# A change to a kernel

A Trainium2 kernel in Tile. Each change is traced through the code before it is run; then its result is given, and at the end why.

## The inputs

From the reference program:

~~~python
D_MODEL = 1024
BATCH = 1
SEQ = 512
DEPTH = 1
DEC_BATCH = 1
DEC_SEQ = 32
PAST_LEN = 256
CHUNK = 64
PLE_DIM = 256
EPS = 1e-6
NEG_INF = -1e30
N_HEADS_A = 16
HEAD_DIM_A = 64
ATT_WIDTH = N_HEADS_A * HEAD_DIM_A
LEFT_CHUNKS = 8
ATT_PAST = LEFT_CHUNKS * CHUNK
BAND = ATT_PAST + CHUNK
REL_CLIP = 128
SSM_EXPAND = 2
D_INNER = SSM_EXPAND * D_MODEL
SSM_HEAD_DIM = 64
N_HEADS_S = D_INNER // SSM_HEAD_DIM
N_GROUPS = 4
HEADS_PER_GROUP = N_HEADS_S // N_GROUPS
D_STATE = 128
SSM_CONV = 4
CONV_DIM = D_INNER + 2 * N_GROUPS * D_STATE
D_FF = 3 * D_MODEL
FFN_CONV = 3
IN_SIZES = (ATT_WIDTH, ATT_WIDTH, ATT_WIDTH, D_INNER, CONV_DIM, N_HEADS_S, 2 * D_MODEL)
N_IN = 3 * ATT_WIDTH + D_INNER + CONV_DIM + N_HEADS_S + 2 * D_MODEL
kernel_name = 'hybrid_streaming_band_attn_ssd_convffn_step'
~~~

The reference program's inputs, by name, type and shape:

~~~text
x_prompt: float32 [1, 512, 1024]
x_sample: float32 [1, 32, 1024]
cache_k: float32 [1, 1, 256, 16, 64]
cache_v: float32 [1, 1, 256, 16, 64]
state_ssm: float32 [1, 1, 32, 64, 128]
state_conv_ssm: float32 [1, 1, 3, 3072]
state_conv_ffn: float32 [1, 1, 2, 6144]
p_prompt: float32 [1, 1, 512, 256]
p_sample: float32 [1, 1, 32, 256]
g_mix: float32 [1, 1024]
w_in: float32 [1, 1024, 10272]
b_gate: float32 [1, 2048]
g_q: float32 [1, 64]
g_k: float32 [1, 64]
rel_bias: float32 [1, 16, 257]
conv_ssm_w: float32 [1, 4, 3072]
conv_ssm_b: float32 [1, 3072]
dt_bias: float32 [1, 32]
a_log: float32 [1, 32]
d_skip: float32 [1, 32]
g_ssm: float32 [1, 2048]
w_proj_a: float32 [1, 1024, 1024]
w_proj_b: float32 [1, 2048, 1024]
w_out: float32 [1, 1024, 1024]
g_ffn: float32 [1, 1024]
w_up: float32 [1, 1024, 6144]
ffn_conv_w: float32 [1, 3, 6144]
ffn_conv_b: float32 [1, 6144]
w_down: float32 [1, 3072, 1024]
g_ple: float32 [1, 1024]
w_ple_gate: float32 [1, 1024, 1024]
w_ple: float32 [1, 256, 1024]
~~~

## The kernel

This version passes the check below. Parts that the changes do not touch are left out, as marked.

~~~python
from collections import deque
from contextlib import ExitStack
import concourse.bass as bass
import concourse.tile as tile
from concourse import mybir
from concourse._compat import with_exitstack
from concourse.masks import make_identity
F32 = mybir.dt.float32
F32R = mybir.dt.float32r
AF = mybir.ActivationFunctionType
ALU = mybir.AluOpType
MUL, ADD, SUB, MAX, MIN = ALU.mult, ALU.add, ALU.subtract, ALU.max, ALU.min
D = 1024
SEQ = 512
SMP = 32
T = SEQ + SMP
HALF = T // 2
KD = 8
PAST = 256
NKS = PAST + SMP
NPAIR = 8
NG = 4
DFF = 3072
CONV = 3072
PLE = 256
EPS = 1e-6
NEG = -1e30
EROW = 640
XW = 3 + SEQ + 3 + SMP
UW = 2 + SEQ + 2 + SMP
C_Z, C_XS, C_B, C_C, C_DT, C_G = 3072, 5120, 7168, 7680, 8192, 8224
def dense_steps():
    def proj(g):
        return [("xbc", "B", g), ("xbc", "C", g)] + [("xbc", "x", i) for i in range(4 * g, 4 * g + 4)]
    def z(g):
        return [("z", i) for i in range(4 * g, 4 * g + 4)]
    def qkv(m):
        return [("qk", m, 0), ("qk", m, 1), ("v", m)]
# ... lines 39 to 48 left out
    def up(t):
        return [(n, i) for i in range(8 * t, 8 * t + 8) for n in ("ug", "uv")]
    def down(t):
        return [("down", t, m) for m in range(8)]
# ... lines 53 to 86 left out
def unit_order():
    return [u for st in dense_steps() for u in units_of(st)]
V_GMIX, V_GSSM, V_GFFN, V_GPLE = 0, 8, 24, 32
V_BG = 40
V_GQ, V_GK = 56, 57
V_DSK = 58
V_CW, V_CB = 74, 74 + 96
V_FW, V_FB = 194, 194 + 144
V_N = 386
@with_exitstack
def trunk(ctx: ExitStack, tc: tile.TileContext, a):
    nc = tc.nc
    V, S, G = nc.vector, nc.scalar, nc.gpsimd
    last_pe = [None]
    class Ordered:
        def _pin(self, ins):
            if last_pe[0] is not None:
                tc.add_manual_dep(ins.ins, last_pe[0].ins.name, ORDER, reason="order")
            last_pe[0] = ins
            return ins
        def matmul(self, *args, **kw):
            return self._pin(nc.tensor.matmul(*args, **kw))
        def transpose(self, *args, **kw):
            return self._pin(nc.tensor.transpose(*args, **kw))
    PE = Ordered()
    order = unit_order()
    LE = "natural_log_exp_and_others"
    ORDER = mybir.DependencyInfo(mybir.DependencyClass.NoSync, mybir.DependencyReason.DATA)
    const = ctx.enter_context(tc.tile_pool(name="const", bufs=1))
    wp = ctx.enter_context(tc.tile_pool(name="wp", bufs=1))
    ep = ctx.enter_context(tc.tile_pool(name="ep", bufs=1))
    pp = ctx.enter_context(tc.tile_pool(name="pp", bufs=1, space=bass.MemoryType.PSUM))
    dram = ctx.enter_context(tc.tile_pool(name="dram", bufs=1, space=bass.MemoryType.DRAM))
    tp = ctx.enter_context(tc.tile_pool(name="tp", bufs=1))
    sp_stack = ExitStack()
    pools = {"sp": sp_stack.enter_context(tc.tile_pool(name="sp", bufs=1))}
    free_slots = deque((tp, i) for i in range(32))
    qkv_slots = deque((tp, i) for i in range(32, 41))
    at_slots = deque()
    held = {}
    def slot(dt=F32, name="t", src=None):
        src = free_slots if src is None else src
        pool, i = src.popleft()
        t = pool.tile([128, T], dt, tag=f"t{i}", name=name, bufs=1)
        held[id(t)] = (t, pool, i, src)
        return t
    def done(*ts):
        for t in ts:
            _, pool, i, src = held.pop(id(t))
            src.append((pool, i))
    def eslot(name="e", dt=F32):
        return ep.tile([128, XW], dt, tag="e", name=name, bufs=6)
    def dps(name="dps"):
        return pp.tile([128, 2, 512], F32, tag="d", name=name, bufs=2)
    def sps(name="sps"):
        return pp.tile([128, 512], F32, tag="s", name=name, bufs=4)
    def spt(shape, tag, bufs):
        return pools["sp"].tile(shape, F32, tag=tag, name=tag, bufs=bufs)
    def h2(ap):
        return ap.rearrange("p (h f) -> p h f", f=HALF)
    def pv(ps, p0=0, p1=128):
        return ps[p0:p1, :, :HALF]
    def big(name):
        return const.tile([128, T], F32, tag=name, name=name)
    S.preload_act_table_set(LE)
    vec = const.tile([128, V_N], F32, name="vec")
    xt = []
    def load_x(k):
        t = slot(name="xin", src=qkv_slots)
        nc.sync.dma_start(t, a["xT"][:, k, :])
        xt.append(t)
    nc.sync.dma_start(vec[:, 0:V_BG], a["vec"][:, 0:V_BG])
    load_x(0)
    r0 = wp.tile([128, 2, 1024], F32, tag="wr", name="wr", bufs=2)
# ... lines 161 to 171 left out
    ctx_s = const.tile([128, 24, 3], F32, name="ctx_s")
    nc.sync.dma_start(ctx_s, a["ctx_s"])
    hb = const.tile([128, 2, 32], F32, name="hb")
    ctx_f = const.tile([128, 48, 2], F32, name="ctx_f")
    cso = const.tile([128, 24, 6], F32, name="cso")
    cfo = const.tile([128, 48, 4], F32, name="cfo")
# ... lines 178 to 187 left out
    PF = 1
    def load(j):
        if 2 * j < len(order) and j not in raws:
            r = wp.tile([128, 2, 1024], F32, tag="wr", name="wr", bufs=2)
            nc.sync.dma_start(r, a["w"][j])
            raws[j] = r
    def prep(u):
# ... lines 195 to 198 left out
        hi = wp.tile([128, 1024], F32R, tag="wh", name="wh", bufs=2)
        lo = wp.tile([128, 1024], F32R, tag="wl", name="wl", bufs=2)
# ... lines 201 to 205 left out
        eng.tensor_tensor(lo, r, hi.bitcast(F32), op=SUB)
        load(u // 2 + 1)
    def prep_part(u, r, c0, c1):
        hi, lo = ready[u]
        S.copy(hi[:, c0:c1], r[:, c0:c1])
        V.tensor_tensor(lo[:, c0:c1], r[:, c0:c1], hi[:, c0:c1].bitcast(F32), op=SUB)
    pos = [0]
    def next_unit(kind, k0, c0):
        u = pos[0]
        assert order[u] == (kind, k0, c0), (order[u], kind, k0, c0)
        pos[0] += 1
        for i in range(u, u + PF + 1):
            prep(i)
        used.add(u)
        return ready.pop(u)
    def mm3(ps, wh, wl, ah, al, first, last):
        for n, (w, x) in enumerate(((wh, ah), (wh, al), (wl, ah))):
            for h in range(2):
                PE.matmul(
                    ps[:, h, :HALF],
                    lhsT=w,
                    rhs=x[:, h * HALF : (h + 1) * HALF],
                    start=first and n == 0,
                    stop=last and n == 2,
                )
# ... lines 231 to 233 left out
    class Dense:
        def __init__(self):
            self.steps = dense_steps()
            self.i = 0
            self.count = 0
            self.cur = None
            self.later = []
# ... lines 241 to 278 left out
        def start(self):
# ... lines 280 to 292 left out
            dt_product()
        def run(self, n):
            for _ in range(n):
                self.chunk()
        def until(self, st):
            e = self.steps.index(st)
            while self.i <= e:
                self.chunk()
        def defer(self, n, fn):
            self.later.append((self.count + n, fn))
    dense = Dense()
    def split(x):
        hi, lo = slot(F32R, "hi"), slot(F32R, "lo")
        S.copy(hi, x)
        V.tensor_tensor(lo, x, hi.bitcast(F32), op=SUB)
        return hi, lo
    def split_g(x, g):
        hi, lo = slot(F32R, "hi"), slot(F32R, "lo")
        S.activation(hi, x, AF.Copy, scale=g)
        V.scalar_tensor_tensor(lo, x, g, hi.bitcast(F32), op0=MUL, op1=SUB)
        return hi, lo
    def add_sq(acc, x, first, eng):
        if first:
            S.activation(acc, x, AF.Square)
        else:
            q = eslot("sq")
            S.activation(q[:, :T], x, AF.Square)
            eng.tensor_tensor(acc, acc, q[:, :T], op=ADD)
    def rstd_of(dst, acc, scale, after=None):
        pre = S.preload_act_table_set(LE) if after else None
        if after:
            tc.add_manual_dep(pre.ins, after[-1].ins.name, ORDER, reason="table")
        for h in range(2):
            sl = slice(h * HALF, (h + 1) * HALF)
            ps = sps("rps")
            mm = PE.matmul(ps[:, :HALF], lhsT=ones, rhs=acc[:, sl], start=True, stop=True)
            ln = S.activation(dst[:, sl], ps[:, :HALF], AF.Ln, bias=eps, scale=scale)
            if pre is not None:
                tc.add_manual_dep(ln.ins, pre.ins.name, ORDER, reason="table")
        S.activation(dst, dst, AF.Exp, scale=-0.5)
    hx = []
    acc = big("acc")
    rw = [prep(u) for u in range(2)]
    for k in range(KD):
        hx.append(split_g(xt[k], vec[:, V_GMIX + k : V_GMIX + k + 1]))
        if k < 2:
            for u in range(2):
                prep_part(u, rw[u], (0, 256)[k], (256, 1024)[k])
    load(1)
    nc.sync.dma_start(hb, a["hb"].unsqueeze(0).to_broadcast([128, 2, 32]))
    nc.sync.dma_start(ctx_f, a["ctx_f"])
    ones = const.tile([128, 128], F32, name="ones")
    G.memset(ones, 1.0)
    ident = const.tile([128, 128], F32, name="ident")
    make_identity(nc, ident)
    bones = const.tile([128, 128], F32R, name="bones")
    G.memset(bones.bitcast(F32), 0.0)
    for j in range(0, 128, 64):
        G.tensor_copy(bones[j : j + 64, j : j + 64], ones[j : j + 64, j : j + 64])
    tri = const.tile([128, 128], F32, name="tri")
    G.affine_select(out=tri, in_=ones, pattern=[[1, 128]], compare_op=ALU.is_ge, fill=0.0,
                    base=0, channel_multiplier=-1)
    eps = const.tile([128, 1], F32, name="eps")
    G.memset(eps, EPS)
    acc2 = slot(name="acc2")
    for k in range(KD):
        if k in (1, 2, 4):
            q = acc2 if k == 1 else eslot("sq")[:, :T]
            G.tensor_tensor(q, xt[k], xt[k], op=MUL)
            if k > 1:
                G.tensor_tensor(acc2, acc2, q, op=ADD)
        else:
            if k == 6:
                V.tensor_tensor(acc, acc, acc2, op=ADD)
            add_sq(acc, xt[k], k == 0, V)
    done(acc2)
    rstd = big("rstd")
    G.tensor_tensor(dtw.rearrange("p (k h) -> p k h", h=32), dtw.rearrange("p (k h) -> p k h", h=32),
                    vec[:, V_GMIX : V_GMIX + KD].unsqueeze(2).to_broadcast([128, KD, 32]), op=MUL)
    sel = const.tile([128, 32], F32, name="sel")
    for j in range(0, 128, 32):
        G.tensor_copy(sel[j : j + 32], ident[j : j + 32, j : j + 32])
    hv = const.tile([128, 138], F32, name="hv")
# ... lines 376 to 378 left out
    gssm_h = const.tile([128, 16], F32, name="gssm_h")
    V.tensor_scalar(gssm_h, vec[:, V_GSSM : V_GSSM + 16], 0.5, None, op0=MUL)
    CH = 5
    tm = const.tile([128, 3, CH, 32], F32, name="tm")
    el = const.tile([128, CH, 32], F32, name="el")
    asc = dram.tile([CH, 32, 128], F32, name="asc")
    bsc = dram.tile([16, 128, EROW], F32, name="bsc")
    def dt_product():
        ps = [sps("dtp") for _ in range(2)]
# ... lines 388 to 398 left out
    def dt_softplus(dtx):
# ... lines 400 to 412 left out
        S.activation(e, e, AF.Exp, scale=-1.0)
        V.tensor_scalar(r, e, 2.0, None, op0=ADD)
        V.reciprocal(r, r)
        V.tensor_tensor(e, e, r, op=MUL)
        V.tensor_tensor(s2, e, e, op=MUL)
# ... lines 418 to 420 left out
        V.scalar_tensor_tensor(p, p, 1.0, e, op0=ADD, op1=MUL)
        V.tensor_scalar(x, x, 0.0, None, op0=MAX)
        dt = tm[:, 0]
        V.scalar_tensor_tensor(dt, p, 2.0, x, op0=MUL, op1=ADD)
        ea = const.tile([128, 32], F32, name="ea")
# ... lines 426 to 428 left out
        dense.defer(32, lambda: dt_sums(dtx, ws, r, dt, agf))
    def dt_sums(dtx, ws, r, dt, agf):
        cp = sps("cum")
        PE.matmul(cp[:, 0:128], lhsT=tri, rhs=agf[:, 0:128], start=True, stop=True)
# ... lines 433 to 465 left out
        done(rb, er)
    def toeplitz(h, n_part, off, n):
        b = bsc[h, 0, off : off + n]
        return bass.AP(tensor=b.tensor, offset=b.offset, ap=[[EROW - 1, n_part], [1, n]])
    def evac_ext(ps, ext, n):
        V.tensor_tensor(ext[:, n : n + HALF], ps[:, 0, :HALF], rstd[:, 0:HALF], op=MUL)
        r = SEQ - HALF
        V.tensor_tensor(ext[:, n + HALF : n + SEQ], ps[:, 1, :r], rstd[:, HALF:SEQ], op=MUL)
        V.tensor_tensor(ext[:, 2 * n + SEQ : 2 * n + T], ps[:, 1, r:HALF], rstd[:, SEQ:T], op=MUL)
    xs = [None] * 16
    bc = {}
    tanhs = []
    def ep_xbc(ps, kind, i):
# ... lines 479 to 481 left out
        else:
            ti = (16 if kind == "B" else 20) + i
            dst = spt([128, T], "bc", 4)
            bc[kind, i] = dst
        ext = eslot("ext")
        G.memset(ext[:, 0:3], 0.0)
        G.tensor_copy(ext[:, 3 + SEQ : 6 + SEQ], ctx_s[:, ti, :])
        evac_ext(ps, ext, 3)
        G.tensor_copy(cso[:, ti, 0:3], ext[:, SEQ : SEQ + 3])
        G.tensor_copy(cso[:, ti, 3:6], ext[:, XW - 3 : XW])
        n = XW - 3
        y = eslot("cv")
        S.activation(y[:, :n], ext[:, 0:n], AF.Identity, scale=hv[:, ti : ti + 1],
                     bias=hv[:, 96 + ti : 97 + ti])
        for j in range(1, 4):
            V.scalar_tensor_tensor(y[:, :n], ext[:, j : j + n], hv[:, 24 * j + ti : 24 * j + ti + 1],
                                   y[:, :n], op0=MUL, op1=ADD)
        th = eslot("th")
        tanhs.append(S.activation(th[:, :n], y[:, :n], AF.Tanh))
        V.scalar_tensor_tensor(dst[:, 0:SEQ], th[:, 0:SEQ], 1.0, y[:, 0:SEQ], op0=ADD, op1=MUL)
        V.scalar_tensor_tensor(dst[:, SEQ:T], th[:, SEQ + 3 : n], 1.0, y[:, SEQ + 3 : n], op0=ADD, op1=MUL)
    def half_tile(name):
        return pools["sp"].tile([128, 4, 128], F32, tag="c", name=name, bufs=12)
    state = {}
    ssd_done = set()
    def ssd_a(g, c):
        q0 = 128 * c
        Q = 128 if c < 4 else SMP
        tk = slice(q0, q0 + Q)
        b, cc = bc["B", g], bc["C", g]
        if c == 4:
            hst = spt([128, 512], "h", 4)
            nc.sync.dma_start(hst, a["hT"][:, 512 * g : 512 * g + 512])
            state[g, "s"] = hst
        inter = c != 0
        sm = sps("cbt")
        PE.matmul(sm[:Q, 0:Q], lhsT=b[:, tk], rhs=cc[:, tk], start=True, stop=True)
        PE.transpose(sm[:Q, 128:256], b[:, tk], ident)
        cbm = spt([128, 128], "cbm", 2)
        V.tensor_tensor(cbm[:Q, :Q], sm[:Q, 0:Q], tri[:Q, :Q], op=MUL)
        btm = spt([128, 128], "btm", 2)
        S.copy(btm[:Q], sm[:Q, 128:256])
        xp = sps("xst")
        for i in range(4):
            PE.transpose(xp[:Q, 128 * i : 128 * i + 128], xs[4 * g + i][:, tk], ident)
        dx = half_tile("dx")
        wj = half_tile("wj")
        xv = xp.rearrange("p (h f) -> p h f", f=64)
        for dst, i in ((dx, 0), (wj, 2)):
            V.tensor_tensor(dst.rearrange("p a (b f) -> p (a b) f", f=64)[:Q], xv[:Q],
                            tm[:Q, i, c, 8 * g : 8 * g + 8].unsqueeze(2).to_broadcast([Q, 8, 64]), op=MUL)
        dxf = dx.rearrange("p a b -> p (a b)")
        wjf = wj.rearrange("p a b -> p (a b)")
        ms, cps = [], []
        for hh in range(2):
            ab = half_tile("ab")
            src = asc[c, 8 * g + 4 * hh : 8 * g + 4 * hh + 4, 0:Q]
            nc.sync.dma_start(ab[:, :, :Q], src.unsqueeze(0).to_broadcast([128, 4, Q]))
            m = half_tile("m")
            for i in range(4):
                hd = 8 * g + 4 * hh + i
                V.tensor_scalar(m[:Q, i, :Q], ab[:Q, i, :Q], tm[:Q, 1, c, hd : hd + 1], 0.0, op0=SUB, op1=MIN)
            S.activation(m[:Q, :, :Q], m[:Q, :, :Q], AF.Exp)
            V.tensor_tensor(m[:Q, :, :Q], m[:Q, :, :Q],
                            cbm[:Q, :Q].unsqueeze(1).to_broadcast([Q, 4, Q]), op=MUL)
            ms.append(m)
            if inter:
                S.activation(ab[:, :, :Q], ab[:, :, :Q], AF.Exp)
                G.tensor_tensor(ab[:, :, :Q], ab[:, :, :Q],
                                cc[:, tk].unsqueeze(1).to_broadcast([128, 4, Q]), op=MUL)
                cps.append(ab)
        return dxf, wjf, btm, ms, cps
    def ssd_b(g, c, dxf, wjf, btm, ms, cps):
        q0 = 128 * c
        Q = 128 if c < 4 else SMP
        tk = slice(q0, q0 + Q)
        inter = c != 0
        hst = state[g, "s"] if c == 4 else state.get(g)
        yp = sps("yps")
        for pr in range(4):
            for hi in range(2):
                hd = 2 * pr + hi
                PE.matmul(yp[64 * hi : 64 * hi + 64, 128 * pr : 128 * pr + Q],
                          lhsT=dxf[:Q, 64 * hd : 64 * hd + 64], rhs=ms[hd // 4][:Q, hd % 4, :Q],
                          start=True, stop=not inter)
            if inter:
                for hi in range(2):
                    hd = 2 * pr + hi
                    PE.matmul(yp[64 * hi : 64 * hi + 64, 128 * pr : 128 * pr + Q],
                              lhsT=hst[:, 64 * hd : 64 * hd + 64], rhs=cps[hd // 4][:, hd % 4, :Q],
                              start=False, stop=True)
        for i in range(4):
            t = xs[4 * g + i]
            V.scalar_tensor_tensor(t[:, tk], t[:, tk], vec[:, V_DSK + 4 * g + i : V_DSK + 4 * g + i + 1],
                                   yp[:, 128 * i : 128 * i + Q], op0=MUL, op1=ADD)
        st = sps("st")
        PE.matmul(st, lhsT=btm[:Q], rhs=wjf[:Q], start=True, stop=True)
        hn = spt([128, 512], "h", 4)
        if inter:
            G.tensor_tensor(hn.rearrange("p (h f) -> p h f", f=64), hst.rearrange("p (h f) -> p h f", f=64),
                            el[:, c, 8 * g : 8 * g + 8].unsqueeze(2).to_broadcast([128, 8, 64]), op=MUL)
            V.tensor_tensor(hn, hn, st, op=ADD)
        else:
            S.copy(hn, st)
        if c == 4:
            nc.sync.dma_start(a["o_hs"][:, 512 * g : 512 * g + 512], hn)
        else:
            state[g] = hn
            ssd_done.add((g, c))
            if c == 3:
                nc.sync.dma_start(a["o_hp"][:, 512 * g : 512 * g + 512], hn)
    ssq = acc
    def ep_z(ps, i):
        assert (i // 4, 3) in ssd_done
        z = eslot("z")
        V.tensor_tensor(h2(z[:, :T]), pv(ps), h2(rstd), op=MUL)
        th = eslot("zt")
        tanhs.append(S.activation(th[:, :T], z[:, :T], AF.Tanh, scale=0.5))
        V.scalar_tensor_tensor(z[:, :T], th[:, :T], 1.0, z[:, :T], op0=ADD, op1=MUL)
        V.tensor_tensor(xs[i], xs[i], z[:, :T], op=MUL)
        add_sq(ssq, xs[i], i == 0, G)
    qk = {}
    table = []
    def do_logexp():
        pre = S.preload_act_table_set(LE)
        for t in tanhs:
            tc.add_manual_dep(pre.ins, t.ins.name, ORDER, reason="table")
        table.append(pre)
    def ep_qk(ps, m, s):
        r = eslot("qr")
        V.tensor_tensor(h2(r[:, :T]), pv(ps), h2(rstd), op=MUL)
        sq = eslot("qs")
        S.activation(sq[:, :T], r[:, :T], AF.Square)
        hi, lo = eslot("qh", F32R), eslot("ql", F32R)
        S.copy(hi[:, :T], sq[:, :T])
        G.tensor_tensor(lo[:, :T], sq[:, :T], hi[:, :T].bitcast(F32), op=SUB)
        t = slot(name="qk", src=qkv_slots)
        qk["qk"[s], m] = t
        dense.defer(9, lambda: qk_norm(m, s, r, hi, lo, t))
    def qk_norm(m, s, r, hi, lo, t):
        sq = eslot("qs")
        for h in range(2):
            sl = slice(h * HALF, (h + 1) * HALF)
            ps2 = sps("qn")
            PE.matmul(ps2[:, :HALF], lhsT=bones, rhs=hi[:, sl], start=True, stop=False)
            PE.matmul(ps2[:, :HALF], lhsT=bones, rhs=lo[:, sl], start=False, stop=True)
            ln = S.activation(sq[:, sl], ps2[:, :HALF], AF.Ln, bias=eps, scale=1.0 / 64)
            tc.add_manual_dep(ln.ins, table[-1].ins.name, ORDER, reason="table")
        S.activation(sq[:, :T], sq[:, :T], AF.Exp, scale=-0.5)
        gg = hv[:, 136:137] if s == 0 else vec[:, V_GK : V_GK + 1]
        V.scalar_tensor_tensor(t, r[:, :T], gg, sq[:, :T], op0=MUL, op1=MUL)
        if s == 1:
            nc.sync.dma_start(a["o_k"][m], t)
    def ep_v(ps, m):
        v = eslot("v")
        V.tensor_tensor(h2(v[:, :T]), pv(ps), h2(rstd), op=MUL)
        nc.sync.dma_start(a["o_v"][m], v[:, :T])
        dense.defer(3, lambda: v_transpose(m, v))
    def v_transpose(m, v):
        ps2 = sps("vt")
        for c in range(4):
            PE.transpose(ps2[:, 128 * c : 128 * c + 128], v[:, 128 * c : 128 * c + 128], ident)
        vt = slot(name="vt", src=qkv_slots)
        S.copy(vt[:, 0:512], ps2)
        ps3 = sps("vs")
        PE.transpose(ps3[:SMP, 0:128], v[:, SEQ:T], ident)
        vs = const.tile([SMP, 128], F32, tag="vs", name="vs", bufs=3)
        S.copy(vs, ps3[:SMP, 0:128])
        qk["v", m] = vt
        qk["s", m] = vs
    def apt(shape, tag, bufs):
        return pools["ap"].tile(shape, F32, tag=tag, name=tag, bufs=bufs)
    def softmax(P, L, B, n):
        nm, sm, rs = (apt([128, 1], "sm", 16) for _ in range(3))
        V.tensor_tensor_reduce(out=P, in0=L, in1=B, scale=1.0, scalar=3e38, op0=ADD, op1=MIN,
                               accum_out=nm[:n])
        S.activation(P, P, AF.Exp, scale=-1.0, bias=nm[:n], accum_out=sm[:n])
        V.reciprocal(rs[:n], sm[:n])
        V.tensor_scalar(P, P, rs[:n], None, op0=MUL)
    att = {}
    bias = {}
    def att_load(m):
        att[m] = slot(name="at", src=at_slots)
        ck = qk["ck", m] = apt([128, PAST], "ck", 2)
        nc.sync.dma_start(ck, a["ck"][m])
        cv = qk["cv", m] = apt([128, 2, 128], "cv", 2)
        nc.sync.dma_start(cv, a["cv"][m])
        bs = qk["bs", m] = apt([64, NKS], "bs", 2)
        for hi in range(2):
            nc.sync.dma_start(bs[32 * hi : 32 * hi + 32], toeplitz(2 * m + hi, SMP, 255, NKS))
        for hi in range(2):
            b = apt([128, 512], "bias", 4)
            nc.sync.dma_start(b, toeplitz(2 * m + hi, 128, 127, 512))
            G.memset(b[0:64, 448:512], -NEG)
            bias[m, hi] = b
    stk = {}
    def stack(m, hi):
        q, k = qk["q", m], qk["k", m]
        def st(n, tag):
            return pools["ap"].tile([128, n], F32R, tag=tag, name=tag, bufs=1)
        kl = st(512, "kl") if hi == 0 else stk[0][2]
        a0, b0 = 64 * hi, 64 - 64 * hi
        own, oth = slice(a0, a0 + 64), slice(b0, b0 + 64)
        qs, ks = st(384, f"qs{hi}"), st(512, f"ks{hi}")
        S.copy(ks[own], k[own, 0:512])
        G.tensor_copy(ks[oth], k[own, 0:512])
        S.copy(qs[own], q[own, 128:512])
        V.tensor_tensor(qs[oth], q[own, 128:512], qs[own].bitcast(F32), op=SUB)
        G.tensor_tensor(kl[own], k[own, 0:512], ks[own].bitcast(F32), op=SUB)
        stk[hi] = qs, ks, kl
    def att_a(m, i):
        q, k = qk["q", m], qk["k", m]
        if i < 0:
            ck, bs = qk["ck", m], qk["bs", m]
            L = sps("Ls")
            for hi in range(2):
                p0 = 64 * hi
                o = slice(32 * hi, 32 * hi + 32)
                PE.matmul(L[o, 0:PAST], lhsT=q[p0 : p0 + 64, SEQ:T], rhs=ck[p0 : p0 + 64, :],
                          start=True, stop=True)
                PE.matmul(L[o, PAST:NKS], lhsT=q[p0 : p0 + 64, SEQ:T], rhs=k[p0 : p0 + 64, SEQ:T],
                          start=True, stop=True)
            P = apt([64, NKS], "Ps", 2)
            softmax(P, L[:64, :NKS], bs, 64)
            return [P]
        n = 128 * (i + 1)
        Ps = []
        Ls = []
        for hi in range(2):
            p0 = 64 * hi
            L = sps("L")
            own = slice(p0, p0 + 64)
            if i == 0:
                PE.matmul(L[:, :n], lhsT=q[own, 0:n], rhs=k[own, 0:n], start=True, stop=True)
            else:
                qs, ks, kl = stk[hi]
                sl = slice(n - 256, n - 128)
                PE.matmul(L[:, :n], lhsT=qs[:, sl], rhs=ks[:, 0:n], start=True, stop=False)
                PE.matmul(L[:, :n], lhsT=qs[own, sl], rhs=kl[own, 0:n], start=False, stop=True)
            Ls.append(L)
        for hi in range(2):
            P = apt([128, 512], "P", 4)
            softmax(P[:, :n], Ls[hi][:, :n], bias[m, hi][:, 512 - n : 512], 128)
            Ps.append(P)
        return Ps
    def att_b(m, i, Ps):
        if i < 0:
            P = Ps[0]
            tq = sps("Ts")
            PE.transpose(tq[:, 0:64], P[:, 0:128], ident[:64, :64])
            PE.transpose(tq[:, 64:128], P[:, 128:256], ident[:64, :64])
            PE.transpose(tq[:SMP, 128:192], P[:, 256:288], ident[:64, :64])
            pt = apt([128, 192], "pts", 2)
            S.copy(pt[:, 0:128], tq[:, 0:128])
            S.copy(pt[:SMP, 128:192], tq[:SMP, 128:192])
            return [pt]
        n = 128 * (i + 1)
        pts = []
        for hi in range(2):
            tq = sps("Tp")
            for j in range(i + 1):
                PE.transpose(tq[:, 128 * j : 128 * j + 128], Ps[hi][:, 128 * j : 128 * j + 128], ident)
            pt = apt([128, 512], "PT", 2)
            S.copy(pt[:, :n], tq[:, :n])
            pts.append(pt)
        return pts
    def att_c(m, i, pts):
        at, vt, vs = att[m], qk["v", m], qk["s", m]
        O = sps("O")
        if i < 0:
            cv = qk["cv", m]
            pt = pts[0]
            for j in range(3):
                for hi in range(2):
                    p0 = 64 * hi
                    lhs = cv[:, j, p0 : p0 + 64] if j < 2 else vs[:, p0 : p0 + 64]
                    kk = 128 if j < 2 else SMP
                    PE.matmul(O[p0 : p0 + 64, 0:SMP], lhsT=lhs,
                              rhs=pt[:kk, 64 * j + 32 * hi : 64 * j + 32 * hi + 32],
                              start=j == 0, stop=j == 2)
            S.copy(at[:, SEQ:T], O[:, 0:SMP])
            return
        n = 128 * (i + 1)
        for j in range(i + 1):
            for hi in range(2):
                p0 = 64 * hi
                PE.matmul(O[p0 : p0 + 64, 0:128], lhsT=vt[:, 128 * j + p0 : 128 * j + p0 + 64],
                          rhs=pts[hi][:, 128 * j : 128 * j + 128], start=j == 0, stop=j == i)
        S.copy(at[:, 128 * i : n], O[:, 0:128])
        if i == 3:
            done(qk["q", m], qk["k", m], vt)
    def do_ssd_end():
        nc.sync.dma_start(a["o_cs"], cso)
        sp_stack.close()
        atp = ctx.enter_context(tc.tile_pool(name="atp", bufs=1, reuse_waits="tile"))
        at_slots.extend((atp, i) for i in range(41, 49))
        pools["stack"] = ExitStack()
        pools["ap"] = pools["stack"].enter_context(tc.tile_pool(name="ap", bufs=1, reuse_waits="tile"))
    rs = []
    def do_att_end():
        pools["stack"].close()
        tp2 = ctx.enter_context(tc.tile_pool(name="tp2", bufs=1, reuse_waits="tile"))
        free_slots.extend(qkv_slots)
        qkv_slots.clear()
        free_slots.extend((tp2, i) for i in range(49, 62))
    gate = {}
    def ep_gate(ps, m, i):
        t = slot(name="g", src=qkv_slots if qkv_slots else free_slots)
        held[id(t)] = held[id(t)][:3] + (free_slots,)
        V.tensor_tensor(h2(t), pv(ps), h2(rstd), op=MUL)
        tanhs.append(S.activation(t, t, AF.Tanh, scale=0.5, bias=hv[:, 120 + 8 * i + m : 121 + 8 * i + m]))
        gate[i, m] = t
        if i == 1:
            V.scalar_tensor_tensor(t, t, 1.0, rs[0], op0=ADD, op1=MUL)
            if m == 7:
                for p in hx:
                    done(*p)
                done(rs[0])
    ah = []
    def acts_pa(st):
        if st[1] == 0:
            for j in range(8):
                held[id(att[j])] = held[id(att[j])][:3] + (free_slots,)
                ah.append(split(att[j]))
                done(att[j])
        return ah
    def ep_pa(ps, m):
        t = gate[0, m]
        V.scalar_tensor_tensor(h2(t), h2(t), 1.0, pv(ps), op0=ADD, op1=MUL)
        if m == 7:
            for p in ah:
                done(*p)
            rs.append(slot(name="rssm"))
            dense.defer(2, lambda: rstd_of(rs[0], ssq, 0.25 / 2048, tanhs))
    yh = []
    def acts_pb(st):
        if st[1] == 0:
            for i in range(16):
                yh.append(split_g(xs[i], gssm_h[:, i : i + 1]))
                held[id(xs[i])] = held[id(xs[i])][:3] + (free_slots,)
                done(xs[i])
        return yh
    mh = []
    def ep_pb(ps, m):
        t = gate[1, m]
        V.tensor_tensor(h2(t), h2(t), pv(ps), op=MUL)
        V.tensor_tensor(t, t, gate[0, m], op=ADD)
        hi, lo = slot(F32R, "mh"), slot(F32R, "ml")
        S.activation(hi, t, AF.Copy, scale=0.5)
        V.scalar_tensor_tensor(lo, t, 0.5, hi.bitcast(F32), op0=MUL, op1=SUB)
        mh.append((hi, lo))
        done(t, gate[0, m])
        if m == 7:
            for p in yh:
                done(*p)
    x = []
    xh = []
    def acts_out(st):
        if st[1] == 0:
            for j in range(8):
                t = slot(name="x")
                nc.sync.dma_start(t, a["xT"][:, j, :])
                x.append(t)
        return mh
    def ep_out(ps, m):
        V.tensor_tensor(h2(x[m]), h2(x[m]), pv(ps), op=ADD)
        xh.append(split_g(x[m], vec[:, V_GFFN + m : V_GFFN + m + 1]))
        add_sq(acc, x[m], m == 0, V)
        if m == 7:
            for p in mh:
                done(*p)
            dense.defer(7, lambda: rstd_of(rstd, acc, 1.0 / D, tanhs))
    def conv_up(ps, i):
        ext = eslot("uext")
        G.memset(ext[:, 0:2], 0.0)
        G.tensor_copy(ext[:, 2 + SEQ : 4 + SEQ], ctx_f[:, i, :])
        evac_ext(ps, ext, 2)
        G.tensor_copy(cfo[:, i, 0:2], ext[:, SEQ : SEQ + 2])
        G.tensor_copy(cfo[:, i, 2:4], ext[:, UW - 2 : UW])
        n = UW - 2
        y = eslot("ucv")
        S.activation(y[:, :n], ext[:, 0:n], AF.Identity, scale=vec[:, V_FW + i : V_FW + i + 1],
                     bias=vec[:, V_FB + i : V_FB + i + 1])
        for j in range(1, 3):
            V.scalar_tensor_tensor(y[:, :n], ext[:, j : j + n], vec[:, V_FW + 48 * j + i : V_FW + 48 * j + i + 1],
                                   y[:, :n], op0=MUL, op1=ADD)
        return y
    mid = {}
    gelus = []
    def ep_ug(ps, i):
        n = UW - 2
        yg = mid[i] = conv_up(ps, i)
        gelus.append(S.activation(yg[:, :n], yg[:, :n], AF.Gelu_apprx_tanh))
# ... lines 875 to 891 left out
    def ep_down(ps, t, m):
        V.tensor_tensor(h2(x[m]), h2(x[m]), pv(ps), op=ADD)
        if t == 2:
            xp.append(split_g(x[m], vec[:, V_GPLE + m : V_GPLE + m + 1]))
            add_sq(acc, x[m], m == 0, V)
        if m == 7:
            for i in range(8 * t, 8 * t + 8):
                done(*mid[i])
# ... lines 900 to 902 left out
    def acts_pw(st):
        if st[1] == 0:
            for t in pt_raw:
                ph.append(split(t))
                done(t)
        return ph
    def ep_pw(ps, m):
        t = slot(name="pw")
        S.copy(h2(t), pv(ps))
        pw.append(t)
        if m == 7:
            dense.defer(4, lambda: rstd_of(rstd, acc, 1.0 / D, gelus))
    def ep_final(ps, m):
        t = eslot("pg")
        V.tensor_tensor(h2(t[:, :T]), pv(ps), h2(rstd), op=MUL)
        S.activation(t[:, :T], t[:, :T], AF.Tanh, scale=0.5)
        V.scalar_tensor_tensor(t[:, :T], t[:, :T], 1.0, pw[m], op0=ADD, op1=MUL)
        V.scalar_tensor_tensor(x[m], t[:, :T], 0.5, x[m], op0=MUL, op1=ADD)
        nc.sync.dma_start(a["o_y"][m], x[m])
    def last_gate():
        t, m = eslot("pg"), 7
        pss = [sps("gps") for _ in range(2)]
        w = next_unit(*units_of(("gate", m))[0])
        for h in range(2):
            sl = slice(h * HALF, (h + 1) * HALF)
            for n in range(KD):
                wh, wl = (v[:, 128 * n : 128 * n + 128] for v in w)
                for i, (l, r) in enumerate(((wh, xp[n][0]), (wh, xp[n][1]), (wl, xp[n][0]))):
                    PE.matmul(pss[h][:, :HALF], lhsT=l, rhs=r[:, sl], start=n == i == 0,
                              stop=n == KD - 1 and i == 2)
            V.tensor_tensor(t[:, sl], pss[h][:, :HALF], rstd[:, sl], op=MUL)
            S.activation(t[:, sl], t[:, sl], AF.Tanh, scale=0.5)
            V.scalar_tensor_tensor(t[:, sl], t[:, sl], 1.0, pw[m][:, sl], op0=ADD, op1=MUL)
# ... lines 936 to 950 left out
    })
    dense.start()
    dense.until(("xbc", "x", 3))
    dense.run(6)
    dense.run(16)
    prev = None
    for n in range(20):
        g, c = n // 5, (4, 0, 1, 2, 3)[n % 5]
        nxt = (g, c) + ssd_a(g, c)
        dense.run(7)
        if prev is not None:
            ssd_b(*prev)
        prev = nxt
        dense.run(6)
        if n == 14:
            for m in (0, 3):
                dense.later.append((8 * dense.steps.index(("qk", m, 0)), do_logexp))
    ssd_b(*prev)
    do_ssd_end()
    FILL = {-1: (2, 2), 0: (2, 2), 1: (2, 3), 2: (3, 2), 3: (3, 3)}
    todo = [(m, i) for m in range(NPAIR) for i in range(-1, 4)]
    prev = None
    att_load(0)
    dense.run(8)
    for st in todo + [None]:
        if st is not None:
            if st[1] == 1 and st[0] + 1 < NPAIR:
                att_load(st[0] + 1)
            nxt = st + (att_a(*st),)
            if st[1] < 1:
                stack(st[0], st[1] + 1)
        fa, fb = FILL[prev[1] if prev else -1]
        if prev is not None and prev[0] >= 6:
            fb += 1
        dense.run(fa)
        if prev is not None:
            pts = att_b(*prev)
            dense.run(fb)
            att_c(prev[0], prev[1], pts)
        prev = nxt
    do_att_end()
    while dense.i < len(dense.steps) - 1:
        dense.chunk()
    last_gate()
    assert pos[0] == len(order)
def pack(inp):
# ... lines 997 to 1007 left out
    def feat(t, n):
        return t.reshape(n, 128).T
    def toks(p, s, n):
        return np.concatenate([p, s], 0).T.reshape(n, 128, T).transpose(1, 0, 2)
    cw = f["conv_ssm_w"][0]
    fw = f["ffn_conv_w"][0]
    vec = np.concatenate(
        [feat(f["g_mix"][0], 8), feat(f["g_ssm"][0], 16), feat(f["g_ffn"][0], 8), feat(f["g_ple"][0], 8),
         feat(f["b_gate"][0], 16), np.tile(f["g_q"][0], 2)[:, None], np.tile(f["g_k"][0], 2)[:, None],
# ... lines 1017 to 1020 left out
    ck, cv = f["cache_k"][0, 0], f["cache_v"][0, 0]
# ... lines 1022 to 1036 left out
_OUTS = {
# ... lines 1038 to 1042 left out
    def tok(t):
        return t.transpose(2, 0, 1).reshape(T, 1024)
# ... lines 1045 to 1054 left out
def kernel(**inputs):
# ... lines 1056 to 1061 left out
    for name, arr in packed.items():
        arrays["in_" + name] = arr
        aps[name] = nc.dram_tensor("in_" + name, arr.shape, mybir.dt.from_np(arr.dtype), kind="ExternalInput").ap()
    for name, shape in _OUTS.items():
        aps[name] = nc.dram_tensor("out_" + name, shape, F32, kind="ExternalOutput").ap()
# ... lines 1067 to 1071 left out
~~~

## The check

Each version is built for the chip and then run in the instruction-level simulator with its race detector on. The run must end, and the outputs must be finite and agree with the reference within bounds. A version can fail by a data race, a semaphore race, a deadlock, NaN or inf, wrong values, a read of memory that it has not written, or a refusal by the build. The simulator fills memory that was never written with NaN and refuses most reads of bytes that still belong to an earlier tile. Tile gives a tile its slot at its first write; tiles of one tag take their slots in the order in which the code first writes them, while other ready work may be reordered; a deadlock over slots is found when the kernel is built. The race detector takes semaphore waits and drains, with what follows from them, as order. Queue order serves between TensorE's matmuls and transposes, except in the row-tile case below; on another engine it does not order a compute instruction's write after an earlier compute instruction's read, whatever the distance. It also counts as data races, when nothing orders them, two engines on one PSUM bank and 32-partition quadrant, reads included; two matmuls from different row tiles of one tiling mode into one bank and quadrant; and two Pool instructions in which different Q7 cores both read or both write the same 16 partitions, the cores being counted from each operand's start partition. A wait on an engine's compute instruction covers its earlier compute instructions. Most reads of SBUF or PSUM bytes last written under another tensor's name are refused, padding included.

## Change 1, to the kernel above

~~~diff
--- before.py
+++ after.py
@@ -661,14 +661,17 @@
     att = {}
     bias = {}
     def att_load(m):
-        att[m] = slot(name="at", src=at_slots)
-        ck = qk["ck", m] = apt([128, PAST], "ck", 2)
-        nc.sync.dma_start(ck, a["ck"][m])
-        cv = qk["cv", m] = apt([128, 2, 128], "cv", 2)
-        nc.sync.dma_start(cv, a["cv"][m])
-        bs = qk["bs", m] = apt([64, NKS], "bs", 2)
-        for hi in range(2):
-            nc.sync.dma_start(bs[32 * hi : 32 * hi + 32], toeplitz(2 * m + hi, SMP, 255, NKS))
+        if m not in att:
+            att[m] = slot(name="at", src=at_slots)
+        if m % 2 == 0:
+            bs = qk["bs", m] = apt([128, NKS], "bs", 1)
+            for p in range(2):
+                ck = qk["ck", m + p] = apt([128, PAST], "ck", 2)
+                nc.sync.dma_start(ck, a["ck"][m + p])
+                cv = qk["cv", m + p] = apt([128, 2, 128], "cv", 2)
+                nc.sync.dma_start(cv, a["cv"][m + p])
+            for j in range(4):
+                nc.sync.dma_start(bs[32 * j : 32 * j + 32], toeplitz(2 * m + j, SMP, 255, NKS))
         for hi in range(2):
             b = apt([128, 512], "bias", 4)
             nc.sync.dma_start(b, toeplitz(2 * m + hi, 128, 127, 512))
@@ -692,17 +695,15 @@
     def att_a(m, i):
         q, k = qk["q", m], qk["k", m]
         if i < 0:
-            ck, bs = qk["ck", m], qk["bs", m]
             L = sps("Ls")
-            for hi in range(2):
-                p0 = 64 * hi
-                o = slice(32 * hi, 32 * hi + 32)
-                PE.matmul(L[o, 0:PAST], lhsT=q[p0 : p0 + 64, SEQ:T], rhs=ck[p0 : p0 + 64, :],
-                          start=True, stop=True)
-                PE.matmul(L[o, PAST:NKS], lhsT=q[p0 : p0 + 64, SEQ:T], rhs=k[p0 : p0 + 64, SEQ:T],
-                          start=True, stop=True)
-            P = apt([64, NKS], "Ps", 2)
-            softmax(P, L[:64, :NKS], bs, 64)
+            for s in (0, 1):
+                for j in range(4):
+                    mm, own = m + j // 2, slice(64 * (j % 2), 64 * (j % 2) + 64)
+                    r = qk["k", mm][own, SEQ:T] if s else qk["ck", mm][own, :]
+                    PE.matmul(L[32 * j : 32 * j + 32, PAST if s else 0 : NKS if s else PAST],
+                              lhsT=qk["q", mm][own, SEQ:T], rhs=r, start=True, stop=True)
+            P = apt([128, NKS], "Ps", 1)
+            softmax(P, L[:, :NKS], qk["bs", m], 128)
             return [P]
         n = 128 * (i + 1)
         Ps = []
@@ -728,12 +729,12 @@
         if i < 0:
             P = Ps[0]
             tq = sps("Ts")
-            PE.transpose(tq[:, 0:64], P[:, 0:128], ident[:64, :64])
-            PE.transpose(tq[:, 64:128], P[:, 128:256], ident[:64, :64])
-            PE.transpose(tq[:SMP, 128:192], P[:, 256:288], ident[:64, :64])
-            pt = apt([128, 192], "pts", 2)
-            S.copy(pt[:, 0:128], tq[:, 0:128])
-            S.copy(pt[:SMP, 128:192], tq[:SMP, 128:192])
+            PE.transpose(tq[:, 0:128], P[:, 0:128], ident)
+            PE.transpose(tq[:, 128:256], P[:, 128:256], ident)
+            PE.transpose(tq[:SMP, 256:384], P[:, 256:288], ident)
+            pt = apt([128, 384], "pts", 1)
+            S.copy(pt[:, 0:256], tq[:, 0:256])
+            S.copy(pt[:SMP, 256:384], tq[:SMP, 256:384])
             return [pt]
         n = 128 * (i + 1)
         pts = []
@@ -746,21 +747,25 @@
             pts.append(pt)
         return pts
     def att_c(m, i, pts):
-        at, vt, vs = att[m], qk["v", m], qk["s", m]
         O = sps("O")
         if i < 0:
-            cv = qk["cv", m]
             pt = pts[0]
-            for j in range(3):
-                for hi in range(2):
-                    p0 = 64 * hi
-                    lhs = cv[:, j, p0 : p0 + 64] if j < 2 else vs[:, p0 : p0 + 64]
-                    kk = 128 if j < 2 else SMP
-                    PE.matmul(O[p0 : p0 + 64, 0:SMP], lhsT=lhs,
-                              rhs=pt[:kk, 64 * j + 32 * hi : 64 * j + 32 * hi + 32],
-                              start=j == 0, stop=j == 2)
-            S.copy(at[:, SEQ:T], O[:, 0:SMP])
+            for w in range(2):
+                cv, vs = qk["cv", m + w], qk["s", m + w]
+                for j in range(3):
+                    for hi in range(2):
+                        p0 = 64 * hi
+                        lhs = cv[:, j, p0 : p0 + 64] if j < 2 else vs[:, p0 : p0 + 64]
+                        kk = 128 if j < 2 else SMP
+                        o = 128 * j + 64 * w + 32 * hi
+                        PE.matmul(O[p0 : p0 + 64, SMP * w : SMP * w + SMP], lhsT=lhs, rhs=pt[:kk, o : o + 32],
+                                  start=j == 0, stop=j == 2)
+            for w in range(2):
+                if m + w not in att:
+                    att[m + w] = slot(name="at", src=at_slots)
+                S.copy(att[m + w][:, SEQ:T], O[:, SMP * w : SMP * w + SMP])
             return
+        at, vt = att[m], qk["v", m]
         n = 128 * (i + 1)
         for j in range(i + 1):
             for hi in range(2):
@@ -967,19 +972,23 @@
                 dense.later.append((8 * dense.steps.index(("qk", m, 0)), do_logexp))
     ssd_b(*prev)
     do_ssd_end()
-    FILL = {-1: (2, 2), 0: (2, 2), 1: (2, 3), 2: (3, 2), 3: (3, 3)}
-    todo = [(m, i) for m in range(NPAIR) for i in range(-1, 4)]
+    FILL = {(0, -1): (3, 3), (0, 0): (2, 2), (0, 1): (2, 3), (0, 2): (3, 2), (0, 3): (3, 3),
+            (1, 0): (3, 2), (1, 1): (2, 3), (1, 2): (3, 3), (1, 3): (3, 3)}
+    todo = [(m, i) for m in range(NPAIR) for i in range(-1 + m % 2, 4)]
     prev = None
     att_load(0)
+    stack(0, 0)
     dense.run(8)
     for st in todo + [None]:
         if st is not None:
             if st[1] == 1 and st[0] + 1 < NPAIR:
                 att_load(st[0] + 1)
             nxt = st + (att_a(*st),)
-            if st[1] < 1:
-                stack(st[0], st[1] + 1)
-        fa, fb = FILL[prev[1] if prev else -1]
+            if st[1] == 3 and st[0] + 1 < NPAIR:
+                stack(st[0] + 1, 0)
+            elif st[1] == 0:
+                stack(st[0], 1)
+        fa, fb = FILL[prev[0] % 2, prev[1]] if prev else FILL[0, -1]
         if prev is not None and prev[0] >= 6:
             fb += 1
         dense.run(fa)
~~~

### Trace

1. The hunks, in order.
- `att_load`: `ck` and `cv` (tags "ck", "cv", bufs 2) are loaded for pairs m and m+1 on even m; `bs` becomes [128, NKS], bufs 1, four DMAs; `att[m]` is taken only if absent.
- `att_a`, i < 0: eight matmuls into one PSUM tile `L` (tag "s"), four heads at partitions 32j; `P` becomes [128, NKS], bufs 1.
- `att_b`, i < 0: 128-wide transposes into `tq[:, 0:384]`; `pt` becomes [128, 384], bufs 1.
- `att_c`, i < 0: two pairs w into `O[:, 32w : 32w+32]`; reads `qk["s", m + w]`; writes `att[m + w]`.
- Schedule: `todo` drops (odd m, -1); new `FILL`; `stack` calls move.

2. Score matmuls, `att_a(0, -1)`. `own = slice(64 * (j % 2), ...)`, output `L[32 * j : 32 * j + 32, ...]`. In issue order:
- s=0, columns 0:256: j=0 operand rows 0:64, output partitions 0:32; j=1 rows 64:128, 32:64; j=2 rows 0:64, 64:96; j=3 rows 64:128, 96:128.
- s=1, columns 256:288: the same four pairings.
Do two row tiles meet in one bank and quadrant? Quadrant j is written only by the two matmuls with that j, and both use the rows `64 * (j % 2)`. The check counts such a race only for one bank and quadrant, so this closes. 288 fp32 is 1152 bytes, inside the 2 KiB bank. Each matmul has `start=True, stop=True`; the Trainium skill's "PSUM — Partial Sum Buffer" says that flag clears bits and leaves data, so the s=0 columns survive s=1.

3. Is output start partition 96 legal? The Trainium skill's "TensorE: Matmul & The Clock Gate" lists tile positions 0, 32, 64 and 96, the column being the output's start partition. The same page warns that quadrant 3 of the `xbus_sel` table is "not supported"; that remark concerns that field, and the page also reports a measured 4×4 packing that uses all four column groups. No printed matmul of the passing code starts at 96, so this stays a build risk that the page's list does not confirm.

4. `softmax(P, L[:, :NKS], qk["bs", m], 128)`. `bs[32j : 32j+32]` is loaded from head `2 * m + j`. Row block j of `L` is pair `m + j // 2`, half `j % 2`, which is head 2m + j. For m=6 the heads are 12 to 15, inside `bsc`'s 16. All 128 × 288 elements of `L` and `bs` are written first.

5. `att_b`. `P[:, 0:128]` transposed gives keys on partitions and column 32j + query. Blocks land at 0, 128 and 256; the third has 32 partitions. The copies take `tq[:, 0:256]` and `tq[:SMP, 256:384]`, exactly the written regions, both on ScalarE.

6. `att_c`. `o = 128 * j + 64 * w + 32 * hi` equals 128j + 32(2w + hi), the column of head 2(m+w) + hi. The last case, j=2, w=1, hi=1, gives 352:384 with `kk = SMP`, which is written. The group for w=0 ends at j=2 before w=1 starts, so the bit clear by w=1 hits only finished sums. The hi=0 and hi=1 groups interleave on partitions 0:64 and 64:128, different quadrants. All operands start at partition 0, so one row position is used. Values are right provided the operands are ready.

7. Slots in pool "ap". `att_load(2)` is issued at step (1, 1) and reuses both `ck`, both `cv` and the single `bs` slot. Their last readers are `att_a(0, -1)` and `att_c(0, -1)`, traced at steps (0,-1) and (0,0), so no wait points forward. `P` and `pt` of bufs 1 are consumed within one step of being made and remade nine steps later. Growth per partition: `pts` 1536 bytes before and after; `bs` and `Ps` shrink from 2304 to 1152 each. `att[1]` is taken in `att_c(0, -1)` during step (0,0); `att_load(1)` at (0,1) finds it present. Eight slots serve eight pairs. `vs` has bufs 3; pairs m and m+1 are read together, and the reader of `vs` 0 precedes the write of `vs` 3 unless the dense stream is three pairs ahead.

8. `stack`. `stack(m, 1)` at (m, 0) reads `kl` from `stk[0][2]`, made by `stack(m, 0)` at (m-1, 3) or before the loop. At (m, 3) `att_a` is traced before `stack(m+1, 0)`, so the bufs 1 tiles `qs0`, `ks0`, `kl` are rewritten after their last reader, and Tile orders that. `kl[64:128]` is read only for hi=1, from step (m, 1), after `stack(m, 1)` wrote it.

9. Moved reads: who has written `qk["q", m+1]` and `qk["k", m+1]` at step (m, -1)? `ep_qk` registers the tile with `qk["qk"[s], m] = t`, but the write is `dense.defer(9, lambda: qk_norm(...))`, nine chunks later. A read traced in that gap reads an unwritten tile; a read before `ep_qk` stops the trace on a missing key.

10. Can the nine `qkv_slots` hold what is needed? Each pair takes q, k and vt, three slots, returned only by `done(qk["q", m], qk["k", m], vt)` in `att_c(m, 3)`. `att_a(2, -1)` needs q and k of pairs 2 and 3. `att_c(1, 3)` is traced later in that same step, so pair 1 still holds 3, pair 2 holds up to 3, and q3, k3 take 2: eight of nine. Pair 0 is freed by `att_c(0, 3)`, at the end of step (1, 0). If pair 2 holds its three by then, q3 and k3 are allocated only after that point.

11. Chunks from there to `att_a(2, -1)`: step (1,1) runs FILL[1,0] = 5, (1,2) runs FILL[1,1] = 5, (1,3) runs FILL[1,2] = 6, total 16. With steps of 8 chunks, as `8 * dense.steps.index` suggests, `ep_qk(3, 0)` at offset 0 or later puts `ep_qk(3, 1)` at 8 or later and its `qk_norm` at 17 or later, just past 16. That would be a read of unwritten k3. If vt2 is not yet taken when q3 is allocated, q3 may come earlier and the bound relaxes: slots q1, k1, vt1, q0, k0, vt0, q2, k2 leave one, but `qkv(m)` orders v2 before q3, and vt2 is deferred only 3 chunks, so vt2 takes it first.

12. Correction to step 11: `chunk` and `dense_steps` are left out, so the exact position of epilogues and deferred calls within the count is not shown, and a margin of one chunk cannot be settled. The old code needed pair m+1 at (m+1, -1), 24 chunks per pair; the new code needs odd pairs a whole pair earlier, at 47 chunks per two pairs. The first case, `att_a(0, -1)`, reads q1 and k1 after only `dense.run(8)`, and `stack(0, 0)` reads q0 and k0 eight chunks earlier than before.

13. Weighing. Indices, PSUM groups, row tiles and pool slots close in steps 2 to 8. Two points stay open: the dense lead for odd pairs, where the printed counts are tight against the nine slots and the deferral of 9, and the output at partition 96. Both are met while tracing or building, before the simulator runs: a missing key, an empty slot deque or a refused tile position stops the build, and an unwritten tile is a read fault if the build lets it through. Neither is certain from the printed lines, but the unchanged lead and the count in step 11 lean toward failure. The forecast is a refusal at build, with an unwritten read second.

Verdict before the run: the build refuses it (chance of passing: 36 in 100).

### Result

The version read memory that it had not written, or went out of bounds.

~~~text
RuntimeError: Attempt to read data for sbuf tensor qk_5193 (id: 655) accessed memory that's potentially conflicting with
  - qk_3624 (line 130, id: 426)
~~~

## Trying a fix

Step 11 found this: `att_a(2, -1)` reads k3 before its deferred `qk_norm`. By that count qk_5193 (id 655) is likely k3, and qk_3624 (id 426) the earlier `qk` tile whose bytes its slot holds. The repair tried here delays these reads without delaying `att_c(m, 3)`.

~~~diff
--- before.py
+++ after.py
@@ -975,5 +975,5 @@
     FILL = {(0, -1): (3, 3), (0, 0): (2, 2), (0, 1): (2, 3), (0, 2): (3, 2), (0, 3): (3, 3),
             (1, 0): (3, 2), (1, 1): (2, 3), (1, 2): (3, 3), (1, 3): (3, 3)}
-    todo = [(m, i) for m in range(NPAIR) for i in range(-1 + m % 2, 4)]
+    todo = [(m, i) for m in range(NPAIR) for i in (range(4) if m % 2 else (0, 1, -1, 2, 3))]
     prev = None
     att_load(0)
~~~

Counted from `att_load(0)` plus `dense.run(8)`, the joint score reads for pair 2 move from chunk 45 to 55. `att_c(0, 3)` stays at 29, so k3 gets ten more chunks and the nine slots return as before; pairs 5 and 7 gain alike. `stack` and `att_load` still precede their readers. The margin rests on left-out `chunk` lines; an ordering or PSUM fault hidden by the first could appear, but passing is likelier. Chance of passing: 83 in 100.

The patched version passed the check.

The pass confirms that the joint reads came too early and that ten more chunks before `att_a(2, -1)` suffice. The exact margin, and k3 as the tile named, rest on left-out lines; the patched version was not run on a chip. The patch cures the fault and keeps the batching, but even pairs' sample steps come two steps later. For pair 7 the gain is eleven chunks, not ten, because `prev[0] >= 6` adds one to `fb`. Shortening `dense.defer(9, ...)` inside the attention phase is another place to try.

## Why change 1 failed

The rule comes from the code: `ep_qk` publishes the tile with `qk["qk"[s], m] = t`, and a read traced before `qk_norm` has no earlier writer to wait on, so it sees the slot's previous tenant. Before the change the attention first read k3 at `att_a(3, -1)`, 76 chunks after `do_ssd_end()`, against 53 with it. A chip would be harmed too: the matmul would use stale data, keys if the tile is k3 (not run).

The trace in hindsight. Steps 9 to 11 reached the fault: "That would be a read of unwritten k3." Step 12 withdrew it as a margin that "cannot be settled", and step 13 then ranked it second: "The forecast is a refusal at build". For that it assumed a missing key or an empty deque without checking. The key is set nine chunks before the write, so lateness inside that window stops nothing while tracing, and step 11's count of 16 lands inside it.

Step 13 also said both points are "met while tracing or building"; the message is the simulator's refusal. The other suspicion, output at partition 96, is no refusal: the failing version, with those matmuls, was built and reached the simulator, and the patched version keeps them and passes.

Step 12's "47 chunks per two pairs" is false: 6+4+5+5+6 = 26 and 5+5+6+6 = 22 make 48.

To carry over. When a change moves a read of a tile earlier in a hand-interleaved schedule, count to the point where the deferred write is traced, not where the tile's name is registered. If the name is registered first and the slot is reused, a late write shows as a stale read in the run, not as a stop while building.
